# A change to a kernel

A Trainium2 kernel in raw Bass. Each change is traced through the code before it is run; then its result is given, and at the end why.

## The inputs

From the reference program:

~~~python
D_MODEL = 1024
BATCH = 1
SEQ = 512
DEPTH = 1
DEC_BATCH = 8
DEC_SEQ = 8
PAST_LEN = 1024
PAGE_SIZE = 128
HEAD_DIM = 64
ATTN_HEADS = 8
DILATED_GROUPS = ((128, 1), (512, 4), (2048, 16))
N_GROUPS = 3
ATTN_WIDTH = ATTN_HEADS * HEAD_DIM
RWKV_HEADS = 8
RWKV_WIDTH = RWKV_HEADS * HEAD_DIM
DECAY_LORA = 64
ICLR_LORA = 64
GATE_LORA = 128
D_FF = 2816
Q_BLOCK = 128
RMS_EPS = 1e-6
LN_X_EPS = 64e-5
ATTN_COLS = N_GROUPS * 3 * ATTN_WIDTH
SHIFT_SPLITS = (RWKV_WIDTH, 2 * RWKV_WIDTH, 3 * RWKV_WIDTH, 3 * RWKV_WIDTH + DECAY_LORA, 3 * RWKV_WIDTH + DECAY_LORA + ICLR_LORA)
SHIFT_COLS = 3 * RWKV_WIDTH + DECAY_LORA + ICLR_LORA + GATE_LORA
GATE_COLS = 2 * D_MODEL
IN_COLS = ATTN_COLS + SHIFT_COLS + GATE_COLS
kernel_name = 'hybrid_dilated_rwkv7_decoder_step'
~~~

The reference program's inputs, by name, type and shape:

~~~text
x_prompt: float32 [1, 512, 1024]
x_sample: float32 [8, 8, 1024]
cache_kv_w128: float32 [1, 8, 128, 2, 8, 64]
cache_kv_w512: float32 [1, 8, 512, 2, 8, 64]
cache_kv_w2048: float32 [1, 8, 1024, 2, 8, 64]
state_wkv: float32 [1, 8, 8, 64, 64]
state_shift: float32 [1, 8, 1792]
ffn1_norm: float32 [1, 1024]
ffn1_w_gate: float32 [1, 1024, 2816]
ffn1_w_up: float32 [1, 1024, 2816]
ffn1_w_down: float32 [1, 2816, 1024]
mix_norm: float32 [1, 1024]
w_in: float32 [1, 1024, 8448]
attn_q_norm: float32 [1, 3, 64]
attn_k_norm: float32 [1, 3, 64]
rwkv_mu: float32 [1, 1792]
rwkv_w0: float32 [1, 512]
rwkv_w_lora_up: float32 [1, 64, 512]
rwkv_a0: float32 [1, 512]
rwkv_a_lora_up: float32 [1, 64, 512]
rwkv_g_lora_up: float32 [1, 128, 512]
rwkv_k_k: float32 [1, 512]
rwkv_k_a: float32 [1, 512]
rwkv_r_k: float32 [1, 8, 64]
rwkv_ln_gain: float32 [1, 512]
rwkv_ln_bias: float32 [1, 512]
w_branch_attn: float32 [1, 512, 1024]
w_branch_rwkv: float32 [1, 512, 1024]
w_out: float32 [1, 1024, 1024]
ffn2_norm: float32 [1, 1024]
ffn2_w_gate: float32 [1, 1024, 2816]
ffn2_w_up: float32 [1, 1024, 2816]
ffn2_w_down: float32 [1, 2816, 1024]
~~~

## The kernel

This version passes the check below. Parts that the changes do not touch are left out, as marked.

~~~python
from contextlib import ExitStack
import numpy as np
import concourse.bass as bass
from concourse import mybir
F32 = mybir.dt.float32
F32R = mybir.dt.float32r
ALU = mybir.AluOpType
ACT = mybir.ActivationFunctionType
AX = mybir.AxisListType
D, FF = 1024, 2816
SEQ, DB, DS = 512, 8, 8
NS = DB * DS
NT = SEQ + NS
HC = NT // 2
KD = D // 128
NF = FF // 128
HALF = NF // 2
CT = 4
# ... lines 19 to 25 left out
NCH = SEQ // CH
NEG = -3.0e37
CK = (128, 512, 512)
# ... lines 29 to 63 left out
def constants():
# ... lines 65 to 88 left out
    reset[0:SEQ:CH] = 0
    reset[SEQ::DS] = 0
# ... lines 91 to 120 left out
    def __init__(self, eng, sem):
        self.eng, self.sem, self.base, self.k = eng, sem, 0, 0
    def __call__(self, ins):
        ins.then_inc(self.sem, 1)
        self.k += 1
        self.eng.wait_ge(self.sem, self.base + self.k)
    def enter(self, i, per):
        self.saved, self.per = self.base + self.k, per
        self.base, self.k = self.saved + i * per, 0
    def leave(self, count):
        assert self.k == self.per, (self.k, self.per)
        self.base, self.k = self.saved + count * self.per, 0
class Drained:
    def __init__(self, eng):
        self.eng = eng
    def __call__(self, ins):
        self.eng.drain()
def build(nc, t):
    ctx = ExitStack()
    sems = {}
    def sem(name):
        if name not in sems:
            sems[name] = ctx.enter_context(nc.semaphore(name))
# ... lines 144 to 149 stand in the diff
        rw_hi, rw_lo = sb(ctx, "rw_hi", [128, CT, NT], F32R), sb(ctx, "rw_lo", [128, CT, NT], F32R)
        rw_half = sb(ctx, "rw_half", [128, KD, NT])
        w_raw = [sb(ctx, "w_raw%d" % i, [128, W11]) for i in range(2)]
        w_hi = [sb(ctx, "w_hi%d" % i, [128, W11], F32R) for i in range(2)]
        w_lo = [sb(ctx, "w_lo%d" % i, [128, W11], F32R) for i in range(2)]
        par = sb(ctx, "par", [128, NPAR, 1])
        con = sb(ctx, "con", [128, NCONST])
        ps = ctx.enter_context(nc.psum_tensor("ps", [128, 8, 512], F32))
        with ExitStack() as c:
            hp_hi = sb(c, "hp_hi", [128, KD, NT], F32R)
        o_rw, o_at = sb(ctx, "o_rw", [128, CT, NT]), sb(ctx, "o_at", [128, CT, NT])
        beside_x = ExitStack()
        x = sb(beside_x, "x", [128, KD, NT])
        nry = sb(beside_x, "nry", [128, NT])
        def K(name, rows=128):
            o, w = KCOL[name]
            return con[0:rows, o:o + w]
        def P1(name, i=0):
            return par[:, COLS[name] + i]
        with ExitStack() as c:
            g_hi, g_lo = sb(c, "g_hi", [128, HALF, NT], F32R), sb(c, "g_lo", [128, HALF, NT], F32R)
            sg, gt = sb(c, "sg", [128, NT]), sb(c, "gt", [128, NT])
            sq_ffn = [sb(c, "sq%d" % i, [128, NT]) for i in range(2)]
            nrt_first, hf_first = sb(c, "nrt_first", [128, NT]), [sb(c, "hf_first%d" % i, [128, NT]) for i in range(2)]
        with ExitStack() as c:
# ... lines 175 to 184 stand in the diff
        with ExitStack() as c:
            LR, LM, ZZ, XX, XT = ([sb(c, "%s%d" % (n, h), [128, 512]) for h in range(2)]
                                  for n in ("lraw", "lmask", "zz", "xx", "xt"))
            PR = [sb(c, "praw%d" % i, [128, NT]) for i in range(2)]
            UR, UK = sb(c, "u_r", [128, NT]), sb(c, "u_k", [128, NT])
            UW, UG = sb(c, "u_wa", [128, NT]), sb(c, "u_g", [128, NT])
            SW, AA, CC, CX = (sb(c, n, [128, NT]) for n in ("sw", "aa", "cum", "cumx"))
            EP, EM, TT = (sb(c, n, [128, NT]) for n in ("exp_p", "exp_m", "tmp"))
            FM = early[:, 0:5 * NT].rearrange("p (a n) -> p a n", a=5)
            KA, BH, KH, RH, UV = (FM[:, i] for i in range(5))
            TOK = sb(c, "tok", [128, 4, 4, 128])
            MV, UU, XTK = (early[:, 5 * NT + 512 * i:5 * NT + 512 * (i + 1)].rearrange("p (t n) -> p t n", t=4) for i in range(3))
            ST = early[:, 5 * NT + 1536:5 * NT + 1536 + (NCH + 1) * DH].rearrange("p (c n) -> p c n", n=DH)
            XK, W1, GG = sb(c, "xk", [128, 512]), sb(c, "w1", [128, 4, 128]), sb(c, "gg", [128, 2, 4, 128])
            LO = [sb(c, "lora%d" % i, [128, 128]) for i in range(2)]
            SH, SH0 = sb(c, "sh", [128, SHT, 9]), sb(c, "sh0", [128, SHT, DB])
            GL, CEN = sb(c, "gl", [128, 512]), sb(c, "centring", [128, 128])
            with ExitStack() as c1:
                hp_lo = sb(c1, "hp_lo", [128, KD, NT], F32R)
            BN = sb(c, "bonus", [128, CT, NT])
            GS = [sb(c, "gate_out%d" % i, [128, NT]) for i in range(2)]
            SV, SVP = sb(c, "sv", [128, CT, 5, NS]), sb(c, "svp", [128, CT, DB])
        with ExitStack() as c:
            work = sb(c, "work", [128, 4, NT])
            asq, art = (work[:, 0], work[:, 2]), work[:, 3]
            SB = work[:, :, :].rearrange("p a n -> p (a n)")[:, 0:NKEY]
            VT, VR = sb(c, "vtok", [128, 4, 128]), sb(c, "vres", [128, 2, 4, 128])
            QP = sb(c, "qperm", [128, SEQ])
            VS = sb(c, "vsam", [64, 3, 128])
            PB = sb(c, "probs", [128, 2, 2, 512])
            VP = PB[:, 0].rearrange("p h (r n) -> p (h r) n", r=2)
# ... lines 216 to 221 stand in the diff
            KV = [sb(c, "kv%d" % i, [128, 1152]) for i in range(DB)]
            OS = sb(c, "osam", [128, 256])
            ON = work[:, :, :].rearrange("p a n -> p (a n)")[:, 1792:2304].rearrange("p (n d) -> p n d", n=4)
            nmx, lsum, rsum = (sb(c, n, [128, 2, 2]) for n in ("nmx", "lsum", "rsum"))
            smx, sls, gap = (sb(c, n, [128, 1]) for n in ("smx", "sls", "gap"))
        def flat(a):
            return a[:, :, :].rearrange("p t n -> p (t n)")
        SLR, SLM, SZZ, SXX, SXT, SNK, SMK, SNB, SMV, SW1 = (a[0:64, :] for a in (
            LR[0], LM[0], ZZ[0], XX[0], XT[0], LM[1], ZZ[1], LR[1], XX[1], XT[1]))
        SUU = flat(W1)[0:64]
        TOS = [a[0:64, 0:512] for a in (CC, CX, EM, EP)]
        SPREAD = [[a[0:64, 0:512] for a in p] for p in ((UR, UK), (PR[0], PR[1]))]
        SXK, SU0 = XK[:, 0:256], SW[:, 0:256]
        SST = TOK[:, :, :, :].rearrange("p a t n -> p a (t n)")
        unit_done, hi_done, lo_done = sem("unit_done"), sem("hi_done"), sem("lo_done")
        loaded = [sem("w_loaded_even"), sem("w_loaded_odd")]
        evac = [sem("set0_evacuated"), sem("set1_evacuated")]
        def bank2(b):
            return ps[:, b:b + 2, 0:HC]
        def two(a):
            return a.rearrange("p (c n) -> p c n", c=2)
        def load_unit(sp, P, par_, src, words):
# ... lines 244 to 246 left out
        def split_hi(act, P, par_, words):
            act.wait_ge(loaded[par_], 16 * (P + 1))
            if not (isinstance(P, int) and P == 0):
                act.wait_ge(unit_done, 2 * P - 1 + par_)
            nc.scalar.activation(w_hi[par_][:, 0:words], w_raw[par_][:, 0:words], ACT.Copy).then_inc(hi_done, 1)
            act.drain()
        def split_lo(pool, P, par_, words):
            pool.wait_ge(hi_done, 2 * P + par_ + 1)
            for i in range(4):
                c = slice(words // 4 * i, words // 4 * (i + 1))
                last = nc.gpsimd.tensor_tensor(w_lo[par_][:, c], w_raw[par_][:, c], w_hi[par_][:, c].bitcast(F32), ALU.subtract)
            last.then_inc(lo_done, 1)
        def unit_wait(pe, P, par_):
            pe.wait_ge(lo_done, 2 * P + par_ + 1)
            if not (isinstance(P, int) and P == 0):
                pe.wait_ge(evac[par_], P)
        def unit_slice(par_, a_hi, a_lo, kw, k, nk, b):
            wk = slice(kw * 128, (kw + 1) * 128)
            for w, a, first, end in ((w_hi, a_hi, True, False), (w_hi, a_lo, False, False), (w_lo, a_hi, False, True)):
                for c in range(2):
                    last = nc.tensor.matmul(ps[:, b + c, 0:HC], w[par_][:, wk], a[:, k, c * HC:(c + 1) * HC],
                                            start=(first and k == 0), stop=(end and k == nk - 1))
            return last
        def three_pass(par_, a_hi, a_lo, k0, nk, b, ready=None):
            for k in range(nk):
                if ready is not None and k >= ready[2]:
                    nc.tensor.wait_ge(sem(ready[0]), ready[1] + k + 1)
                last = unit_slice(par_, a_hi, a_lo, k0 + k, k, nk, b)
            return last
        def unit(pe, P, par_, a_hi=h_hi, a_lo=h_lo, nk=KD, ready=None):
            unit_wait(pe, P, par_)
            three_pass(par_, a_hi, a_lo, 0, nk, 2 * par_, ready).then_inc(unit_done, 1)
        def barrier(eng, n):
            eng.drain().then_inc(sem("phases_over"), 1)
            eng.wait_ge(sem("phases_over"), 3 * n)
# ... lines 282 to 288 left out
        def rsqrt_dve(own, dve, count, src, ry, rt, i, view=two):
# ... lines 290 to 295 left out
            own(nc.vector.scalar_tensor_tensor(ry, rt, 1.5, ry, ALU.subtract, ALU.mult))
# ... lines 297 to 303 left out
        H_HI, H_LO = (h_hi, hp_hi, h_hi, h_hi), (h_lo, hp_lo, h_lo, h_lo)
# ... lines 305 to 335 left out
        def splits_and_squares(act, m, P0, words):
            def some(j, w):
                for q in range(2):
                    split_hi(act, P0 + j + 1, q, w)
                    act.wait_ge(evac[q], P0 + j + 1)
# ... lines 341 to 345 left out
        def h_high(act, s, k):
            act.wait_ge(sem("hf_ready"), 8 * s + k + 1)
            nc.scalar.activation(H_HI[s][:, k, :], HF[s][k % 2], ACT.Copy).then_inc(sem("h_hi_ready"), 1)
            act.drain()
        def h_low(dve, s, k):
            dve.wait_ge(sem("h_hi_ready"), 8 * s + k + 1)
            nc.vector.tensor_tensor(H_LO[s][:, k, :], HF[s][k % 2], H_HI[s][:, k, :].bitcast(F32), ALU.subtract)\
# ... lines 353 to 385 left out
        def ffn_pe(pe, f, P0):
# ... lines 387 to 407 left out
            unit_wait(pe, P0, 0)
            for k in range(KD):
# ... lines 410 to 414 left out
                last = unit_slice(0, h_hi, h_lo, k, k, KD, 0)
            last.then_inc(unit_done, 1)
# ... lines 417 to 421 left out
        def ffn_act(act, f, P0):
            def pair(P, j, words, G):
                act.wait_ge(evac[0], P + 1)
# ... lines 425 to 429 left out
                nc.scalar.activation(g_hi[:, j, :], gt[:, :], ACT.Copy).then_inc(sem("g_hi_ready"), 1)
# ... lines 431 to 452 left out
        def ffn_dve(dve, f, P0):
            def up(half):
                with dve.Fori(0, HALF) as j:
                    P, G = P0 + 15 * half + j, HALF * (2 * f + half) + j
                    dve.wait_ge(unit_done, 2 * P + 1)
                    nc.vector.scalar_tensor_tensor(two(sg[:, :]), bank2(0), back(0), two(nry[:, :]), ALU.mult, ALU.mult).then_inc(evac[0], 1)
                    dve.drain()
                    dve.wait_ge(unit_done, 2 * P + 2)
                    nc.vector.scalar_tensor_tensor(two(gt[:, :]), bank2(2), back(0), two(nry[:, :]), ALU.mult, ALU.mult).then_inc(evac[1], 1)
# ... lines 462 to 466 left out
                    nc.vector.tensor_tensor(g_lo[:, j, :], gt[:, :], g_hi[:, j, :].bitcast(F32),
                                            ALU.subtract).then_inc(sem("g_ready"), 1)
                    dve.drain()
            def added(P, k, q, last=False):
                dve.wait_ge(unit_done, 2 * P + q + 1)
                dve.wait_ge(evac[q], P)
                nc.vector.scalar_tensor_tensor(two(x[:, k, :]), bank2(2 * q), 0.5, two(x[:, k, :]), ALU.mult, ALU.add)\
                    .then_inc(sem("y_ready") if last else evac[q], 1)
                dve.drain()
                if last:
                    dve.drain().then_inc(evac[q], 1)
# ... lines 478 to 550 left out
        def rwkv_pe(pe):
            unit_wait(pe, P_RW, 0)
            for k in range(KD):
# ... lines 554 to 556 left out
                last = unit_slice(0, hp_hi, hp_lo, k, k, KD, 0)
            last.then_inc(unit_done, 1)
            unit(pe, P_RW, 1, hp_hi, hp_lo)
# ... lines 560 to 563 left out
            def fill(slices):
                nonlocal filled
                for _ in range(slices):
# ... lines 567 to 570 left out
                    if k == 0:
                        unit_wait(pe, P, q)
                    last = unit_slice(q, h_hi, h_lo, k, k, KD, 2 * q)
                    if k == KD - 1:
                        last.then_inc(unit_done, 1)
# ... lines 576 to 776 left out
        def rwkv_act(act, own):
            def take(kind, ct, n):
                P, q = rw_unit(kind, ct, n)
                e, tile = (n, 12 + n) if kind == "lora" else (2 + 3 * ct + n, 4 * n + ct)
                act.wait_ge(unit_done, units_until(P, q))
                if e >= 2:
                    act.wait_ge(sem("mixed"), e - 1)
                nc.scalar.activation(two(PR[e % 2][:, :]), bank2(2 * q), ACT.Copy).then_inc(evac[q], 1)
                act.drain()
                act.wait_ge(evac[q], P + 1)
                nc.scalar.activation(SH[:, tile, :], PR[e % 2][:, SEQ - 1:NT:DS], ACT.Copy).then_inc(sem("shift_kept"), 1)
                act.drain()
                split_hi(act, P + 1, q, W8)
            def gate_out(ct, n):
                P, q = rw_unit("gate", ct, n)
                act.wait_ge(unit_done, units_until(P, q))
                if 2 * ct + n // 2:
                    act.wait_ge(sem("gate_stored%d" % (n % 2)), 16 * (2 * ct + n // 2))
                nc.scalar.activation(two(GS[n % 2][:, :]), bank2(2 * q), ACT.Sigmoid).then_inc(evac[q], 1)
                split_hi(act, P + 1, q, W8)
                act.wait_ge(evac[q], P + 1)
                act.dma_start(t["gates"][4 * ct + n], GS[n % 2][:, :]).then_inc(sem("gate_stored%d" % (n % 2)), 16)
            def keep_shift(n):
                P, q = rw_unit("lora", 0, n)
                act.wait_ge(unit_done, units_until(P, q))
                split_hi(act, P + 1, q, W8)
                act.wait_ge(evac[q], P + 1)
                nc.scalar.activation(SH[:, 12 + n, :], PR[n][:, SEQ - 1:NT:DS], ACT.Copy).then_inc(sem("shift_kept"), 1)
# ... lines 805 to 819 left out
            for cc in range(2):
                for c2 in range(2):
# ... lines 822 to 840 left out
                    for i, a in ((0, 3), (1, 2)):
                        act.wait_ge(sem("tr_done"), 4 * ct + i + 1)
                        nc.scalar.activation(TOK[:, a].rearrange("p t n -> p (t n)"), ps[:, 4 + i, :], ACT.Copy).then_inc(sem("tok_a"), 1)
# ... lines 844 to 846 left out
                    nc.scalar.activation(SV[:, ct], FM[:, :, SEQ:NT], ACT.Copy)
                    nc.scalar.activation(SVP[:, ct], EP[:, SEQ + DS - 1:NT:DS], ACT.Copy).then_inc(sem("sv_kept"), 1)
                    act.drain()
                    act.wait_ge(sem("x_kept"), 16)
                    for h in range(2):
                        act.wait_ge(sem("mat_done%d" % h), NPROD * ct + 1)
                        nc.scalar.activation(LR[h][:, 0:256], ps[:, 4 + h, 0:256], ACT.Copy).then_inc(sem("mat_a%d" % h), 1)
                        act.drain()
                    gate_out(ct, 1)
                    for lv in range(5):
                        n = 2 + 3 * lv
                        for h in range(2):
                            act.wait_ge(sem("mat_done%d" % h), NPROD * ct + n + 1)
                            nc.scalar.activation(ZZ[h][:, 0:256], ps[:, 4 + (2 * n + h) % 4, 0:256], ACT.Copy).then_inc(sem("mat_a%d" % h), 1)
# ... lines 861 to 868 left out
                    nc.scalar.activation(MV[:, :, :].rearrange("p t n -> p (t n)"), ps[:, 6, :], ACT.Copy).then_inc(sem("mv_evac"), 1)
                    act.drain()
                    act.wait_ge(sem("xtk_done"), ct + 1)
                    nc.scalar.activation(XTK[:, :, :].rearrange("p t n -> p (t n)"), ps[:, 5, :], ACT.Copy).then_inc(sem("xtk_evac"), 1)
                    act.drain()
                    act.wait_ge(sem("w1_done"), ct + 1)
                    nc.scalar.activation(W1[:, :, :].rearrange("p t n -> p (t n)"), ps[:, 7, :], ACT.Copy).then_inc(sem("w1_evac"), 1)
# ... lines 876 to 878 left out
                    for half in range(2):
                        act.wait_ge(sem("xk_done"), 2 * ct + half + 1)
                        nc.scalar.activation(XK[:, 256 * half:256 * half + 256], ps[:, 6, 0:256], ACT.Copy).then_inc(sem("xk_evac"), 1)
# ... lines 882 to 887 left out
                    nc.scalar.activation(o_rw[:, ct, 0:SEQ], ps[:, 5, :], ACT.Copy).then_inc(sem("o_evac"), 1)
# ... lines 889 to 892 left out
        def rwkv_dve(dve, own):
# ... lines 894 to 900 left out
            def mix(kind, ct, n, out):
# ... lines 902 to 904 left out
                dve.wait_ge(evac[q], P + 1)
                V.tensor_tensor(out[:, 1:SEQ], p[:, 0:SEQ - 1], p[:, 1:SEQ], ALU.subtract)
                V.tensor_scalar(out[:, 0:1], p[:, 0:1], -1.0, None, ALU.mult)
                s, so = (a[:, SEQ:NT].rearrange("p (b t) -> p b t", t=DS) for a in (p, out))
                V.tensor_tensor(so[:, :, 1:DS], s[:, :, 0:DS - 1], s[:, :, 1:DS], ALU.subtract)
                own(V.tensor_tensor(so[:, :, 0], SH0[:, tile, :], s[:, :, 0], ALU.subtract))
                V.scalar_tensor_tensor(out, out, mu, p[:, :], ALU.mult, ALU.add).then_inc(sem("mixed"), 1)
                dve.drain()
            def lora_rooted(n):
                P, q = rw_unit("lora", 0, n)
                dve.wait_ge(unit_done, units_until(P, q))
                V.tensor_tensor(two(PR[n][:, :]), bank2(2 * q), two(nry[:, :]), ALU.mult).then_inc(evac[q], 1)
# ... lines 917 to 932 left out
            for cc in range(2):
                for c2 in range(2):
# ... lines 935 to 940 left out
                    V.tensor_tensor(CX[:, :], CC[:, :], SW[:, :], ALU.subtract).then_inc(sem("cum_ready"), 1)
                    dve.drain()
                    own(V.tensor_scalar(BH, AA[:, :], 1.0, P1("ka", ct), ALU.subtract, ALU.mult))
# ... lines 944 to 1035 left out
                    for ch in range(NCH):
                        e, T = ch % 2, ch // 2
                        if ch:
                            dve.wait_ge(sem("ds_done"), (NCH - 1) * ct + ch)
                        V.tensor_scalar(ST[:, ch + 1, :], ps[:, IN_BANK[e], 64 * T:64 * T + 64], EP[:, 64 * ch + 63:64 * ch + 64], None,
                                        ALU.mult).then_inc(sem("st_ready"), 1)
                        dve.drain()
                    dve.wait_ge(sem("w1_evac"), ct + 1)
                    for h in range(2):
                        dve.wait_ge(sem("u_done"), 2 * ct + h + 1)
                        V.tensor_tensor(UU[:, :, rows_of(h)], ps[:, 6 + h, 0:256].rearrange("p (t n) -> p t n", n=DH),
                                        W1[:, :, rows_of(h)], ALU.add).then_inc(sem("u_ready"), 1)
                        dve.drain()
                    if ct + 1 < CT:
                        mix("mix", ct + 1, 1, UK[:, :])
                        dve.wait_ge(sem("sv_kept"), ct + 1)
                        mix("mix", ct + 1, 2, UV)
        HEADS = [(ct, h) for ct in range(CT) for h in range(2)]
        def hc(ct, h):
            return slice(128 * ct + 64 * h, 128 * ct + 64 * h + 64)
        def mc(ct, h):
            return slice(256 * h + 64 * ct, 256 * h + 64 * ct + 64)
        def rw_unit_of(i):
# ... lines 1059 to 1064 stand in the diff
                if j % 2 == 0 and k == 0:
                    unit_wait(pe, P, q)
                    Pb, qb = rw_unit_of(j // 2 - 1) if j else at_unit(CT - 1, 8)
                    pe.wait_ge(evac[qb], Pb + 1)
                elif k == 0:
                    pe.wait_ge(sem("rw_half_evac"), j // 2 + 1)
                if j == 0:
                    pe.wait_ge(sem("o_split"), k + 1)
                last = unit_slice(q, rw_hi, rw_lo, 4 * (j % 2) + k, k, 4, FBANK)
                if k == 3:
                    last.then_inc(unit_done if j % 2 else sem("half_done"), 1)
            def fill(slices):
                for _ in range(slices if of == CT else 0):
                    half_unit(state[0] // 4, state[0] % 4)
                    state[0] += 1
                for _ in range(0 if of == CT else slices):
                    n, k = state[0] // KD, state[0] % KD
                    P, q = at_unit(of, n)
                    if k == 0:
                        unit_wait(pe, P, q)
                        if of or n:
                            Pb, qb = at_unit(of, n - 1)
                            pe.wait_ge(evac[qb], Pb + 1)
                    last = unit_slice(q, h_hi, h_lo, k, k, KD, FBANK)
                    if k == KD - 1:
                        last.then_inc(unit_done, 1)
# ... lines 1091 to 1209 left out
        def ln_cols(a):
            return a[:, 0:SEQ]
        def ln_out(i):
            return o_rw[:, i, 0:SEQ] if i < CT else o_rw[:, :, SEQ:NT]
        def ln_view(a, i):
            return a[:, 0:SEQ] if i < CT else a[:, 0:CT * NS].rearrange("p (c n) -> p c n", c=CT)
# ... lines 1216 to 1226 left out
        def ln_gate(pe, i):
            pe.wait_ge(sem("rsqrt_read"), RS_FIN + i + 1)
            for ct in ([i] if i < CT else range(CT)):
                c = slice(0, SEQ) if i < CT else slice(SEQ, NT)
# ... lines 1231 to 1244 left out
        def ln_scale(dve, own, i):
# ... lines 1246 to 1248 left out
            if i < CT:
                V.scalar_tensor_tensor(out, ln_view(ps[:, 2, :], i), P1("lng", i), ry, ALU.mult, ALU.mult).then_inc(sem("ln_scaled"), 1)
                dve.drain()
                own(V.scalar_tensor_tensor(out, out, P1("lnb", i), BN[:, i, 0:SEQ], ALU.add, ALU.add))
            else:
# ... lines 1254 to 1259 left out
                own(V.tensor_tensor(out, out, BN[:, :, SEQ:NT], ALU.add))
# ... lines 1261 to 1264 left out
        def raw_out(act, of, n, bank):
            P, q = at_unit(of, n)
            g, kind = QKV_ORDER[n]
            act.wait_ge(unit_done, units_until(P, q))
# ... lines 1269 to 1273 left out
            nc.scalar.activation(two(QKV[:, g, kind, :]), bank2(bank), ACT.Copy).then_inc(evac[q], 1)
# ... lines 1275 to 1278 left out
        def rwsam_act(act, own):
            def take(need, out, src):
                act.wait_ge(sem("smat"), need)
                nc.scalar.activation(out, src, ACT.Copy).then_inc(sem("s_act"), 1)
                act.drain()
            nc.scalar.preload_act_table_set("natural_log_exp_and_others")
            for i in range(2):
                act.wait_ge(sem("s_tr"), i + 1)
                nc.scalar.activation(TOS[i], ps[0:64, 4 + i, :], ACT.Copy).then_inc(sem("s_tok_a"), 1)
# ... lines 1288 to 1307 left out
            nc.scalar.activation(o_rw[:, :, SEQ:NT], ps[:, 4, 0:256].rearrange("p (c n) -> p c n", c=CT), ACT.Copy)\
# ... lines 1309 to 1324 left out
        def rwsam_dve(dve, own):
# ... lines 1326 to 1378 left out
            V.tensor_tensor(o_rw[:, :, SEQ:NT], o_rw[:, :, SEQ:NT], ps[:, 5, 0:256].rearrange("p (c n) -> p c n", c=CT), ALU.add)\
# ... lines 1380 to 1430 left out
        def att_pe(pe):
            for hp in range(CT):
                state = [0]
                fill = ahead_pe(pe, hp + 1, state)
                def own_slices(n, k0, k1):
                    P, q = at_unit(hp, AHEAD + n)
                    if k0 == 0:
                        unit_wait(pe, P, q)
                        if n == 0 and hp:
                            pe.wait_ge(sem("block_scaled"), 4 * hp)
                    for k in range(k0, k1):
                        last = unit_slice(q, h_hi, h_lo, k, k, KD, OWN_BANK[n])
                    if k1 == KD:
                        last.then_inc(unit_done, 1)
# ... lines 1445 to 1456 left out
                def turn_residues():
                    pe.wait_ge(sem("v_placed"), 2 * hp + 2)
                    pe.wait_ge(sem("so_evac"), 1 + hp)
# ... lines 1460 to 1464 left out
                def turn_values():
                    P, q = at_unit(hp, 8)
                    pe.wait_ge(evac[q], P + 1)
# ... lines 1468 to 1470 left out
                    for j in range(3):
                        last = nc.tensor.transpose(ps[0:64, 7, 128 * j:128 * j + 128], QKV[:, j, 2, SEQ:NT], K("ident"))
# ... lines 1473 to 1488 left out
                if True:
                    def sample_cached(g):
                        k0 = sum(CK[:g])
                        for e in range(2):
                            for i in range(4):
                                o = slice(32 * i, 32 * i + 32)
                                last = nc.tensor.matmul(ps[o, SAMPLE_BANK[g], 0:CK[g]], QB[:, g, 2 * i + e, :],
                                                        KV[4 * e + i][:, k0:k0 + CK[g]], start=(g > 0 and e == 0), stop=(e == 1),
# ... lines 1497 to 1500 left out
                    def sample_long():
                        P, q = at_unit(hp, AHEAD + 2)
                        pe.wait_ge(evac[q], P + 1)
# ... lines 1504 to 1508 left out
                    def sample_short():
                        pe.wait_ge(sem("v_evac"), 1 + 2 * hp + 2)
                        for g in range(3):
                            nc.tensor.matmul(ps[:, SAMPLE_BANK[0], 128 + 64 * g:192 + 64 * g], QA[:, g, :], QKV[:, g, 1, SEQ:NT],
                                             start=(g == 0), stop=False, skip_group_check=True)
                        sample_cached(0)
                    def scores(n):
# ... lines 1516 to 1520 left out
                        for back in range(min(n, 1) + 1):
                            k0 = 128 * (n - back)
                            for h in range(2):
                                r, o = rows_of(h), ps[:, SBANK[h], 256 + 128 * back:384 + 128 * back]
                                nc.tensor.matmul(o, QP[r, 128 * n:128 * n + 128], QKV[r, 0, 1, k0:k0 + 128], start=True, stop=True)
# ... lines 1526 to 1601 left out
                    pe.wait_ge(sem("block_biased"), 4 * hp + 4)
                    for n in range(4):
                        last = nc.tensor.transpose(ps[:, OUT_T, 128 * n:128 * n + 128], ON[:, n, :], K("ident"))
                    last.then_inc(sem("out_turned"), 1)
                    fill(SLOTS[hp][6])
                    pe.wait_ge(sem("spt_copied"), 3 * hp + 3)
                    for i in range(DB):
                        pe.wait_ge(sem("kv_in%d" % i), 16 * (2 * hp + 2))
                    for half in range(2):
                        def out_of(i):
                            return ps[32 * i:32 * i + 16, SOUT, 128 * half:128 * half + 128]
                        def rows(i):
                            return slice(16 * (4 * half + i), 16 * (4 * half + i) + 16)
                        for k in range(9):
                            for i in range(4):
                                last = nc.tensor.matmul(out_of(i), SPT[:, k, rows(i)], KV[4 * half + i][:, 128 * k:128 * k + 128],
                                                        start=(k == 0), stop=False)
                                if k == 8:
                                    last.then_inc(sem("vc_used"), 1)
                        for g in range(3):
                            for i in range(4):
                                last = nc.tensor.matmul(out_of(i), SPT[0:64, 9 + g, rows(i)], VS[:, g, :], start=False, stop=(g == 2))
                        if half == 0:
# ... lines 1625 to 1634 stand in the diff
            own = Drained(act)
            for hp in range(CT):
                def take(of, n):
                    raw_out(act, of, n, FBANK if n < AHEAD else OWN_BANK[n - AHEAD])
                    next_hi(act, of, n)
                def square_of(i):
                    g, kind = QKV_ORDER[NORMS[i]]
                    if i >= 2:
                        act.wait_ge(sem("qk_norm"), 1 + 6 * hp + i - 1)
                    nc.scalar.activation(asq[i % 2], QKV[:, g, kind, :], ACT.Square).then_inc(sem("qk_sq"), 1)
                    act.drain()
                def guess(i):
                    act.wait_ge(sem("qk_norm"), 1 + 6 * hp + i + 1)
                    if i >= 2:
                        act.wait_ge(sem("qk_applied"), 1 + 6 * hp + i - 1)
                    rsqrt_act(own, bank2(NORM_BANK[i]), ary[i % 2], 3)
                square_of(0)
                if hp == 0:
                    next_hi(act, 0, 4)
                square_of(1)
                for n in (1, 2):
                    P, q = at_unit(hp, n)
                    act.wait_ge(evac[q], P + 1)
# ... lines 1658 to 1673 left out
                act.wait_ge(evac[q], P + 1)
# ... lines 1675 to 1677 left out
                if hp + 1 == CT:
                    for j in range(CT):
                        nc.scalar.activation(rw_hi[:, j, :], o_rw[:, j, :], ACT.Copy).then_inc(sem("o_hi_ready"), 1)
# ... lines 1681 to 1688 left out
                def turned(n):
# ... lines 1690 to 1693 left out
                    nc.scalar.activation(PT[0][:, 0:m, :].rearrange("p k n -> p (k n)"), ps[:, TBANK[0], 0:128 * m],
                                         ACT.Copy).then_inc(sem("pt_copied0"), 1)
                    act.drain()
                def sample_turned(tl):
# ... lines 1698 to 1700 left out
                    ins = nc.scalar.activation(SPT[:, 4 * tl:4 * tl + full, :].rearrange("p k n -> p (k n)"), ps[:, b, 0:128 * full], ACT.Copy)
                    if full == 1:
                        ins = nc.scalar.activation(SPT[0:64, 9:12, :].rearrange("p k n -> p (k n)"), ps[0:64, b, 128:512], ACT.Copy)
                    ins.then_inc(sem("spt_copied"), 1)
                    act.drain()
                def ahead(n):
                    if hp + 1 < CT:
                        take(hp + 1, n)
                    elif n < 4:
                        P, q = rw_unit_of(n)
                        split_hi(act, P + 1, q, W8)
                exps(0)
                act.wait_ge(sem("sample_biased"), hp + 1)
                nc.scalar.activation(SB, SB, ACT.Exp, bias=smx[:, :], accum_out=sls[:, :]).then_inc(sem("sample_exp"), 1)
                act.drain()
                exps(1)
                turned(0)
                ahead(0)
                exps(2)
                turned(1)
                exps(3)
                turned(2)
                ahead(1)
                turned(3)
# ... lines 1725 to 1733 stand in the diff
            V = nc.vector
            own = Drained(dve)
            V.memset(OS[:, :], 0.0)
            dve.drain()
            for hp in range(CT):
                if True:
                    def apply(i):
                        g, kind = QKV_ORDER[NORMS[i]]
                        rsqrt_dve(own, dve, RS_ATT + 6 * hp + i + 1, bank2(NORM_BANK[i]), ary[i % 2], art, 3)
                        a = QKV[:, g, kind, :]
                        V.scalar_tensor_tensor(a, a, P1("qg" if kind == 0 else "kg", g), ary[i % 2], ALU.mult, ALU.mult)\
                            .then_inc(sem("qk_applied"), 1)
                        dve.drain()
                    def v_place(n):
                        g = QKV_ORDER[n][0]
                        P, q = at_unit(hp, n)
                        dve.wait_ge(evac[q], P + 1)
                        V.tensor_copy(VP[:, :, :].rearrange("p r (c g j) -> p g r c j", g=2, j=32)[:, g - 1],
                                      QKV[:, g, 2, 0:SEQ].rearrange("p (c j r) -> p r c j", j=32, r=4)).then_inc(sem("v_placed"), 1)
                        dve.drain()
                    def v_out(g):
                        dve.wait_ge(sem("v_tr"), 2 * hp + (1 if g == 2 else 2))
# ... lines 1756 to 1763 left out
                    def permuted():
                        V.tensor_copy(QP[:, :].rearrange("p (n r i) -> p n r i", n=4, r=4),
                                      QKV[:, 0, 0, 0:SEQ].rearrange("p (n i r) -> p n r i", n=4, r=4)).then_inc(sem("q_permuted"), 1)
                        dve.drain()
                    def spread():
                        for h in range(2):
                            r = rows_of(h)
                            src = QKV[r, :, 0, SEQ:NT].rearrange("p g (b t) -> p g b t", t=DS)
# ... lines 1772 to 1828 left out
                    def rw_halves(j):
                        if hp + 1 < CT:
                            return
                        P, q = rw_unit_of(j // 2)
                        dve.wait_ge(sem("rw_gates_in%d" % (j // 4)), 16)
                        if j % 2:
                            dve.wait_ge(unit_done, units_until(P, q))
                        else:
                            dve.wait_ge(sem("half_done"), j // 2 + 1)
                        V.tensor_tensor(two(rw_half[:, j, :]), two(rw_half[:, j, :]), bank2(FBANK), ALU.mult)\
                            .then_inc(evac[q] if j % 2 else sem("rw_half_evac"), 1)
# ... lines 1840 to 1850 left out
                    biased(1)
                    rw_halves(0)
                    turned(0)
                    biased(2)
                    rw_halves(1)
                    scaled(0)
                    turned(1)
                    biased(3)
                    dve.wait_ge(sem("sample_exp"), hp + 1)
                    V.reciprocal(sls[:, :], sls[:, :])
                    dve.drain()
                    V.tensor_scalar(SB, SB, sls[:, :], None, ALU.mult).then_inc(sem("sp_ready"), 1)
                    dve.drain()
                    rw_halves(2)
                    scaled(1)
                    turned(2)
                    rw_halves(3)
                    scaled(2)
                    turned(3)
                    rw_halves(4)
                    scaled(3)
                    rw_halves(5)
                    dve.wait_ge(sem("out_turned"), hp + 1)
# ... lines 1874 to 1880 stand in the diff
                        r = slice(32 * e, 32 * e + 16)
                        ins = V.tensor_copy(OS[r, :], ps[r, SOUT, 0:256])
                    ins.then_inc(sem("os_ready"), 1)
                    dve.wait_ge(sem("os_tr"), hp + 1)
                    for h in range(2):
                        r = rows_of(h)
                        ins = V.tensor_copy(o_at[r, hp, SEQ:NT].rearrange("p (b t) -> p b t", t=DS),
# ... lines 1888 to 1909 stand in the diff
                    split_hi(act, P + 1, q, W8)
                act.wait_ge(sem("mrg_ready"), 1 + j + 1)
                nc.scalar.activation(m_hi[:, j, :], MG[j % 2][:, :], ACT.Copy).then_inc(sem("m_hi_ready"), 1)
                act.drain()
# ... lines 1914 to 1923 stand in the diff
                dve.drain()
            for j in range(KD):
                P, q = at_half_of(j // 2)
                dve.wait_ge(sem("at_gates_in%d" % (j // 2 > 0)), 16)
                if j % 2:
                    dve.wait_ge(unit_done, units_until(P, q))
                else:
                    dve.wait_ge(sem("half_done"), 4 + j // 2 + 1)
                ins = V.tensor_tensor(two(MG[j % 2][:, :]), two(GI[:, j, :]), bank2(2 * (j % 4)), ALU.mult)
                if j % 2:
                    ins.then_inc(evac[q], 1)
                dve.drain()
                V.tensor_tensor(MG[j % 2][:, :], MG[j % 2][:, :], rw_half[:, j, :], ALU.add).then_inc(sem("mrg_ready"), 1)
                dve.drain()
                if j:
                    low(j - 1)
            low(KD - 1)
            dve.wait_ge(sem("x_back"), 16)
            for k in range(KD):
                q, P = k % 2, P_OUT + k // 2
                dve.wait_ge(unit_done, 2 * P + q + 1)
                V.tensor_tensor(two(x[:, k, :]), two(x[:, k, :]), bank2(2 * q), ALU.add).then_inc(evac[q], 1)
                dve.drain()
# ... lines 1947 to 1950 left out
                        add_square(dve, 2, k - 1)
            h_low(dve, 3, KD - 1)
            add_square(dve, 2, KD - 1)
        block = ctx.enter_context(nc.Block())
        own_act, own_dve = sem("act_own_steps"), sem("dve_own_steps")
        from_one = {"pe": ("kc_used", "lora_done", "qk_norm"),
                    "act": ("o_evac",),
                    "dve": ("v_evac", "so_evac", "qk_applied", "m_ready", "mrg_ready")}
        def begin(eng, which):
            for name in from_one[which]:
                eng.drain().then_inc(sem(name), 1)
        @block.tensor
        def _(pe):
            begin(pe, "pe")
            pe.drain().then_inc(sem("vc_used"), DB)
            ffn_pe(pe, 0, P_FFN1)
            pe.drain().then_inc(sem("phases_over"), 1)
            rwkv_pe(pe)
            barrier(pe, 2)
            first = [0]
            fill = ahead_pe(pe, 0, first)
            rwsam_pe(pe, fill)
            assert first[0] == AHEAD * KD
# ... lines 1974 to 1980 stand in the diff
        @block.scalar
        def _(act):
            begin(act, "act")
            own = Own(act, own_act)
            for i in range(XL):
                act.dma_start(x[:, 2 * i:2 * i + 2, :], t["xT"][:, 2 * i:2 * i + 2, :]).then_inc(sem("x_loaded%d" % i), 16)
                if i == 0:
                    act.dma_start(con[:, 0:CFIRST], t["con"][:, 0:CFIRST]).then_inc(sem("con_loaded"), 16)
                    act.dma_start(par[:, :, 0], t["par"]).then_inc(sem("con_loaded"), 16)
            act.dma_start(con[:, CFIRST:NCONST], t["con"][:, CFIRST:NCONST]).then_inc(sem("masks_loaded"), 16)
            first_act(act, own)
            ffn_act(act, 0, P_FFN1)
            barrier(act, 1)
            rwkv_act(act, own)
            barrier(act, 2)
            rwsam_act(act, own)
            barrier(act, 3)
            att_act(act)
            barrier(act, 4)
            merge_act(act)
            nc.scalar.preload_act_table_set("natural_log_exp_and_others")
            root_act(act, own, 2)
            ffn_act(act, 1, P_FFN2)
            barrier(act, 5)
        @block.vector
        def _(dve):
# ... lines 2007 to 2010 left out
            barrier(dve, 1)
            rwkv_dve(dve, own)
            barrier(dve, 2)
            rwsam_dve(dve, own)
            barrier(dve, 3)
            att_dve(dve)
            barrier(dve, 4)
# ... lines 2018 to 2020 left out
            barrier(dve, 5)
        @block.gpsimd
        def _(pool):
# ... lines 2024 to 2029 left out
            for j in range(CT):
                pool.wait_ge(sem("o_hi_ready"), j + 1)
                nc.gpsimd.tensor_tensor(rw_lo[:, j, :], o_rw[:, j, :], rw_hi[:, j, :].bitcast(F32), ALU.subtract).then_inc(sem("o_split"), 1)
# ... lines 2033 to 2037 left out
        def _(sp):
# ... lines 2039 to 2044 left out
            sp.wait_ge(sem("phases_over"), 3 * 1)
# ... lines 2046 to 2060 left out
            sp.wait_ge(sem("phases_over"), 3 * 2)
# ... lines 2062 to 2067 left out
            sp.wait_ge(sem("phases_over"), 3 * 3)
# ... lines 2069 to 2072 left out
            for hp in range(CT):
# ... lines 2074 to 2092 left out
                if hp + 1 == CT:
                    P, q = at_unit(hp, 8)
                    sp.wait_ge(unit_done, units_until(P, q))
# ... lines 2096 to 2104 left out
            sp.wait_ge(sem("phases_over"), 3 * 4)
# ... lines 2106 to 2121 left out
            sp.wait_ge(sem("phases_over"), 3 * 5)
# ... lines 2123 to 2132 left out
def kernel(**inputs):
# ... lines 2134 to 2202 left out
    kv_p = [kv[g, max(0, SEQ - GROUPS[g][0]):SEQ][None, None] for g in range(3)]
    kv_s = [np.concatenate([r["cache_out%d" % g].reshape(DB, -1, 2, 8, DH), kv[g, SEQ:].reshape(DB, DS, 2, 8, DH)], axis=1)[None]
# ... lines 2205 to 2208 left out
    return (y[:SEQ][None], y[SEQ:].reshape(DB, DS, D), *kv_p, wkv_p, sh[None, :1], *kv_s, wkv_s, sh[None, 1:])
~~~

## The check

Each version is built for the chip and then run in the instruction-level simulator with its race detector on. The run must end, and the outputs must be finite and agree with the reference within bounds. A version can fail by a data race, a semaphore race, a deadlock, NaN or inf, wrong values, a read of memory that it has not written, or a refusal by the build. The simulator fills memory that was never written with NaN and refuses most reads of bytes that still belong to an earlier tile.

## Change 1, to the kernel above

~~~diff
--- before.py
+++ after.py
@@ -144,6 +144,7 @@
         return sems[name]
     def sb(c, name, shape, dt=F32):
         return c.enter_context(nc.sbuf_tensor(name, shape, dt))
+    O_LO_AT = 4 * NT + 512 + 1024 + SEQ + 3 * 128 + 2048 + 2 * 512 + 12 * 128
     with ctx:
         with ExitStack() as c:
             h_hi, h_lo = sb(c, "h_hi", [128, KD, NT], F32R), sb(c, "h_lo", [128, KD, NT], F32R)
@@ -175,10 +176,12 @@
             nrt = sb(c, "nrt", [128, NT])
             hf = [sb(c, "hf%d" % i, [128, NT]) for i in range(2)]
         with ExitStack() as c:
-            o_hi, o_lo = sb(c, "o_hi", [128, CT, NT], F32R), sb(c, "o_lo", [128, CT, NT], F32R)
-            m_hi, m_lo = sb(c, "m_hi", [128, KD, NT], F32R), sb(c, "m_lo", [128, KD, NT], F32R)
+            m_hi = sb(c, "m_hi", [128, KD, NT], F32R)
             GI = sb(c, "gate_in", [128, KD, NT])
+            sb(c, "beside_masks", [128, O_LO_AT - 2 * KD * NT + CT * NT])
+            m_lo = sb(c, "m_lo", [128, KD, NT], F32R)
             sA, sR, mA = (sb(c, n, [128, NT]) for n in ("sig_a", "sig_r", "mrg"))
+        o_hi = hp_hi[:, 0:CT, :]
         beside_x.close()
         QKV = sb(ctx, "qkv", [128, 3, 3, NT])
         early = QKV[:, :, :, :].rearrange("p g k n -> p (g k n)")
@@ -216,6 +219,8 @@
             ary = (work[:, 1], PB[:, 1].rearrange("p h n -> p (h n)")[:, 0:NT])
             PT = [sb(c, "pt%d" % h, [128, 4, 128]) for h in range(2)]
             SPT = sb(c, "spt", [128, 12, 128])
+            with ExitStack() as c1:
+                o_lo = sb(c1, "o_lo", [128, CT, NT], F32R)
             MSK, MSC = sb(c, "amask", [128, NMASK]), sb(c, "amask_scaled", [128, 2, 512])
             QB = sb(c, "qblk", [128, 3, DB, 32])
             QA = sb(c, "qall", [128, 3, 128])
@@ -1059,6 +1064,23 @@
             return P_MRG + i // 2, i % 2
         def at_half_of(i):
             return P_MRG + 2 + i // 2, i % 2
+        def att_half(pe, i, half, k0, k1):
+            P, q = at_half_of(i)
+            if half == 0 and k0 == 0:
+                unit_wait(pe, P, q)
+            for k in range(k0, k1):
+                if i == 0 and half == 0:
+                    pe.wait_ge(sem("o_split"), CT + k + 1)
+                last = unit_slice(q, o_hi, o_lo, 4 * half + k, k, 4, 2 * ((2 * i + half) % 4))
+            if k1 == CT:
+                last.then_inc(unit_done if half else sem("half_done"), 1)
+        def att_high(act, k):
+            nc.scalar.activation(o_hi[:, k, :], o_at[:, k, :], ACT.Copy).then_inc(sem("o_hi_ready"), 1)
+            act.drain()
+        def att_low(dve, k):
+            dve.wait_ge(sem("o_hi_ready"), CT + k + 1)
+            nc.vector.tensor_tensor(o_lo[:, k, :], o_at[:, k, :], o_hi[:, k, :].bitcast(F32), ALU.subtract).then_inc(sem("o_split"), 1)
+            dve.drain()
         def ahead_pe(pe, of, state):
             def half_unit(j, k):
                 P, q = rw_unit_of(j // 2)
@@ -1625,10 +1647,17 @@
                             fill(SLOTS[hp][7])
                     last.then_inc(sem("so_done"), 1)
                     fill(SLOTS[hp][8])
+                    if hp + 1 == CT:
+                        P, q = rw_unit_of(3)
+                        pe.wait_ge(evac[q], P + 1)
+                        att_half(pe, 0, 0, 0, CT - 1)
                     pe.wait_ge(sem("os_ready"), hp + 1)
                     for e in range(2):
                         last = nc.tensor.transpose(ps[:, SOUT_T, 128 * e:128 * e + 128], OS[:, 128 * e:128 * e + 128], K("ident"))
                     last.then_inc(sem("os_tr"), 1)
+                    if hp + 1 == CT:
+                        pe.drain().then_inc(sem("phases_over"), 1)
+                        att_half(pe, 0, 1, 0, CT - 1)
                     fill(SLOTS[hp][9])
                     assert state[0] == sum(SLOTS[hp])
         def att_act(act):
@@ -1725,9 +1754,15 @@
                 sample_turned(0)
                 sample_turned(1)
                 ahead(2)
+                if hp + 1 == CT:
+                    act.wait_ge(sem("o_split"), CT)
+                    for k in range(CT - 1):
+                        att_high(act, k)
                 sample_turned(2)
                 ahead(3)
                 ahead(4)
+            act.wait_ge(sem("so_evac"), 1 + CT)
+            att_high(act, CT - 1)
             act.wait_ge(sem("far_v_stored"), 16 * CT)
             act.wait_ge(sem("kv_stored"), 32 * CT)
         def att_dve(dve):
@@ -1874,7 +1909,12 @@
                     V.tensor_copy(o_at[:, hp, 0:SEQ].rearrange("p (n i r) -> p n r i", n=4, r=4),
                                   ps[:, OUT_T, :].rearrange("p (n r i) -> p n r i", n=4, r=4))
                     dve.drain()
+                    if hp + 1 == CT:
+                        att_low(dve, 0)
                     rw_halves(6)
+                    if hp + 1 == CT:
+                        att_low(dve, 1)
+                        att_low(dve, 2)
                     rw_halves(7)
                     dve.wait_ge(sem("so_done"), hp + 1)
                     for e in range(4):
@@ -1888,22 +1928,22 @@
                                             ps[r, SOUT_T, 0:256].rearrange("p (b n) -> p b n", n=32)[:, :, 8 * h:8 * h + 8])
                     ins.then_inc(sem("so_evac"), 1)
                     dve.drain()
+                    if hp + 1 == CT:
+                        att_low(dve, CT - 1)
         MG = (mA, sR)
         def merge_pe(pe):
-            for i in range(4):
-                P, q = at_half_of(i)
-                unit_wait(pe, P, q)
-                three_pass(q, o_hi, o_lo, 0, 4, 2 * (2 * i % 4), ("o_split", CT, 0)).then_inc(sem("half_done"), 1)
-                three_pass(q, o_hi, o_lo, 4, 4, 2 * ((2 * i + 1) % 4)).then_inc(unit_done, 1)
+            for half in range(2):
+                att_half(pe, 0, half, CT - 1, CT)
+            pe.wait_ge(sem("so_evac"), 1 + CT)
+            for i in range(1, 4):
+                for half in range(2):
+                    att_half(pe, i, half, 0, CT)
             unit(pe, P_OUT, 0, m_hi, m_lo, ready=("m_ready", 1, 0))
             unit(pe, P_OUT, 1, m_hi, m_lo)
             with pe.Fori(1, 4) as j:
                 for q in range(2):
                     unit(pe, P_OUT + j, q, m_hi, m_lo)
         def merge_act(act):
-            for k in range(CT):
-                nc.scalar.activation(o_hi[:, k, :], o_at[:, k, :], ACT.Copy).then_inc(sem("o_hi_ready"), 1)
-                act.drain()
             for j in range(KD):
                 if j % 2:
                     P, q = at_half_of(j // 2)
@@ -1914,10 +1954,6 @@
             splits_and_squares(act, 2, P_OUT, W8)
         def merge_dve(dve, own):
             V = nc.vector
-            for k in range(CT):
-                dve.wait_ge(sem("o_hi_ready"), CT + k + 1)
-                V.tensor_tensor(o_lo[:, k, :], o_at[:, k, :], o_hi[:, k, :].bitcast(F32), ALU.subtract).then_inc(sem("o_split"), 1)
-                dve.drain()
             def low(j):
                 dve.wait_ge(sem("m_hi_ready"), j + 1)
                 V.tensor_tensor(m_lo[:, j, :], MG[j % 2][:, :], m_hi[:, j, :].bitcast(F32), ALU.subtract).then_inc(sem("m_ready"), 1)
@@ -1974,7 +2010,6 @@
             pe.drain().then_inc(sem("phases_over"), 1)
             pe.wait_ge(sem("rw_out"), CT + 1)
             att_pe(pe)
-            barrier(pe, 4)
             merge_pe(pe)
             ffn_pe(pe, 1, P_FFN2)
             barrier(pe, 5)
~~~

### Trace

1. Hunks in order.
 - A host constant `O_LO_AT` is added.
 - The merge scope becomes `m_hi`, `GI`, pad `beside_masks`, `m_lo`, `sA`/`sR`/`mA`. `o_hi` becomes a view of `hp_hi`.
 - `o_lo` is placed in the attention scope after `SPT`, under `MSK`.
 - `att_half`, `att_high` and `att_low` are new. They touch `o_split`, `o_hi_ready`, `half_done`, `unit_done` and banks 0 to 7.
 - `att_pe` gains parts of half units 0 and 1 for hp=3 and an early `phases_over` increment.
 - `att_act` gains the highs and `att_dve` the lows.
 - The merge functions lose those parts, and `barrier(pe, 4)` goes.

2. What does `hp_hi[:, 0:CT, :]` lie over? `hp_hi` (8·NT words) is freed just before `o_rw, o_at` (4·NT each), so slices 0..3 are exactly `o_rw` and slices 4..7 are `o_at`. The printed late reads of `o_rw` are the `rw_hi` copies on ACT and Pool's `rw_lo` subtraction, which increments `o_split`. ACT does `act.wait_ge(sem("o_split"), CT)` before `att_high(0)`, so all four Pool reads are over. `o_at` is untouched. The view keeps F32R, and ACT Copy writes it as before.

3. Does `att_high(2)` read a finished `o_at[:, 2]`? Its sample part is written by DVE at the end of hp=2. ACT has by then passed `sample_biased >= 4`, raised in hp=3. If DVE raises it (its line is left out), that is later on the same drained queue. `att_high(3)` waits `so_evac >= 5`: 1 from `begin` plus 4 turns. That holds.

4. Counts. `o_hi_ready`: 4 for rw, then 5..8, and `att_low(k)` waits 4+k+1. `o_split`: Pool gives 1..4. DVE's first needs `o_hi_ready` 5, which follows ACT's wait for `o_split` 4, so the two incrementers cannot mix. PE waits 5, 6, 7 for k=0..2 and 8 for k=3. `half_done`: rw gives 4, then half (0,0) gives 5 when k1 == CT, and DVE waits 4+0+1. `unit_done` rises at half 1. These agree.

5. Can PE, ACT and DVE block each other? PE, after `fill(SLOTS[hp][8])`, waits evac of unit 3, raised by `rw_halves(7)`. DVE reaches that after `att_low(0..2)`, which need ACT's highs. ACT reaches those after `ahead(2)` and `o_split` 4. `ahead(2)` waits for rw unit 2, done at half j=5. PE needs that filled before DVE's `rw_halves(5)`, which precedes the `out_turned` wait. `sample_turned(2)` follows the highs with no wait on DVE's lows in between. `unit_wait(P_MRG+2, 0)` needs the weights split by `ahead(2)`, already issued. Pool's surrounding order is left out. No cycle shows.

6. `phases_over`. PE's fourth increment replaces the barrier's. It follows the `os_tr` transposes, behind `os_ready`, which DVE raises after barrier 3, so it cannot meet the target of 9. Target 12 still needs ACT and DVE. PE's fifth needs FFN2 work by both. Sound.

7. PSUM. Half (0,0) uses banks 0,1 and half (0,1) banks 2,3. All ACT reads ended before `spt_copied` 3·hp+3, and DVE's through `rw_halves(7)` are covered by the evac wait. Only `SOUT` and `SOUT_T` are live. Their numbers are left out. The later `pe.wait_ge(sem("so_evac"), 1 + CT)` stands before banks 4..7, which fits both lying there. The open accumulation in banks 0..3 keeps its written-bits, since `first_mm` clears only its own bank (the Trainium skill, "PSUM — Partial Sum Buffer").

8. Is `o_lo` where the pad is? The merge scope opens above `x` (8·NT) and `nry` (NT). The attention scope opens above `qkv` (9·NT) at the same base. So both start at one address B. Attention in words: work 2304, VT 2816, VR 3840, QP 4352, VS 4736, PB 6784, PT 7808, SPT 9344. `O_LO_AT` = 9344, so `o_lo` is 9344..11648. Merge: `m_hi` 0..4608, `GI` 4608..9216, pad of 9344−9216+2304 = 2432 up to 11648, `m_lo` 11648..16256, `sA` to 16832, `sR` to 17408, `mA` to 17984. The pad covers `o_lo`.

9. Does `att_low(0)` overwrite live attention data? It runs after `out_turned` and lies over `MSK`, `MSC` and perhaps `QB`, `QA`. The masks were used for biasing, and `QB`/`QA` were read by earlier PE matmuls, which complete in order. `KV`, still read by PE, begins at 11520+NMASK. It is clear if NMASK is at least 128, which is left out but very likely.

10. After PE's early signal, may others write what PE still reads? PE reads `o_hi`, `o_lo` and weights. `GI` and `m_hi` end at 9216, below `o_lo`. The `GI` load lines are left out. If it is after target 12, PB, PT and SPT are dead because PE drained.

11. Which tensors of other scopes share addresses with the moved `m_hi` and `m_lo`? The scope before it starts at B too: `nrt` 0..576 and `hf` 576..1728. The FFN scope: g_hi 6336, g_lo 12672, sg 13248, gt 13824, `sq_ffn` 13824..14976, `nrt_first` to 15552, `hf_first` 15552..16704. In the old layout o_hi/o_lo held 0..4608, m_hi 4608..9216, m_lo 9216..13824 and GI 13824..18432. So `hf` lay on dead `o_hi`, and `sq_ffn` and `hf_first` lay on dead `GI`. None touched `m_hi` or `m_lo`.

12. New overlaps: `hf` is on `m_hi[1..2]`, `sq_ffn` on `m_lo[3..5]`, and `hf_first` on `m_lo[6..7]` and the start of `sA`.

13. Are these written while PE still reads m? The merge's last loop adds `x[k]` after unit k of P_OUT. It is interleaved with `add_square(dve, 2, k - 1)` and closes with `h_low(dve, 3, KD - 1)`. So `HF[3][k % 2]` and the squares of step 2 are produced per k, beside the output projection. At k=1, say, `x[0]` is complete, its square and gained copy are formed, and PE runs units 1 to 7, each reading all eight slices of `m_hi` and `m_lo`. No wait holds the writer until unit 7 ends.

14. Which buffers serve? The `HF` and square tables are in left-out lines. The printed tensors by those names are `hf`, `hf_first` and `sq_ffn`, and each now lies on m. Only a choice such as `sA`, `sR`, `mA` or `GI` for both would escape. The diff alters no such table. `nrt` alone would be harmless if used only after the last unit.

15. Weighing. Semaphore counts, PSUM order and the `o_hi`/`o_lo` placement hold on the printed lines. The riskiest place is the moved `m_hi`/`m_lo` under the next norm's scratch. If step 3's `HF` is `hf` or `hf_first`, or the squares go to `sq_ffn`, an ACT or DVE write meets PE's reads of m with no order, and the race detector would stop there before wrong values show. The deciding table is unseen, so this is likely rather than certain. The forecast is a data race.

Verdict before the run: it fails with a data race (chance of passing: 42 in 100).

### Result

The version passed the check.

## Why change 1 passed

A near version failed with a data race:

~~~text
RaceCondition: Single-core race (core 0)
WRITE(h_hi) without proper synchronization with prior op READ(rw_hi) which is PE instruction #9935, but this WRITE is only synchronized with PE instructions through #9922.
Prior Instruction I-8391 :  PE Matmult out=[dt.float32@ps_set:[[4096, 128], [1, 288]]] in=[dt.float32r@rw_hi_set:[[2304, 128], [1, 288]], dt.float32r@w_lo1_set:[[1408, 128], [1, 128]]] start_tensor_calc=False stop_tensor_calc=False tile_size=(128, 128) tile_position=(0, 0) 
Current Instruction I-11385 : ACT Activation out=[dt.float32r@h_hi_set:[[4608, 128], [1, 576]]] in=[dt.float32@o_at_set:[[2304, 128], [1, 576]], 0, 1, 0] func=ActivationFunctionType.Copy  update:S[o_hi_ready]++1
~~~

From that version to this one:

~~~diff
--- before.py
+++ after.py
@@ -145,4 +145,5 @@
     def sb(c, name, shape, dt=F32):
         return c.enter_context(nc.sbuf_tensor(name, shape, dt))
+    O_LO_AT = 4 * NT + 512 + 1024 + SEQ + 3 * 128 + 2048 + 2 * 512 + 12 * 128
     with ctx:
         with ExitStack() as c:
@@ -176,7 +177,10 @@
             hf = [sb(c, "hf%d" % i, [128, NT]) for i in range(2)]
         with ExitStack() as c:
-            m_hi, m_lo = sb(c, "m_hi", [128, KD, NT], F32R), sb(c, "m_lo", [128, KD, NT], F32R)
+            m_hi = sb(c, "m_hi", [128, KD, NT], F32R)
             GI = sb(c, "gate_in", [128, KD, NT])
+            sb(c, "beside_masks", [128, O_LO_AT - 2 * KD * NT + CT * NT])
+            m_lo = sb(c, "m_lo", [128, KD, NT], F32R)
             sA, sR, mA = (sb(c, n, [128, NT]) for n in ("sig_a", "sig_r", "mrg"))
+        o_hi = hp_hi[:, 0:CT, :]
         beside_x.close()
         QKV = sb(ctx, "qkv", [128, 3, 3, NT])
@@ -216,4 +220,6 @@
             PT = [sb(c, "pt%d" % h, [128, 4, 128]) for h in range(2)]
             SPT = sb(c, "spt", [128, 12, 128])
+            with ExitStack() as c1:
+                o_lo = sb(c1, "o_lo", [128, CT, NT], F32R)
             MSK, MSC = sb(c, "amask", [128, NMASK]), sb(c, "amask_scaled", [128, 2, 512])
             QB = sb(c, "qblk", [128, 3, DB, 32])
@@ -1066,13 +1072,13 @@
                 if i == 0 and half == 0:
                     pe.wait_ge(sem("o_split"), CT + k + 1)
-                last = unit_slice(q, h_hi, h_lo, 4 * half + k, k, 4, 2 * ((2 * i + half) % 4))
+                last = unit_slice(q, o_hi, o_lo, 4 * half + k, k, 4, 2 * ((2 * i + half) % 4))
             if k1 == CT:
                 last.then_inc(unit_done if half else sem("half_done"), 1)
         def att_high(act, k):
-            nc.scalar.activation(h_hi[:, k, :], o_at[:, k, :], ACT.Copy).then_inc(sem("o_hi_ready"), 1)
+            nc.scalar.activation(o_hi[:, k, :], o_at[:, k, :], ACT.Copy).then_inc(sem("o_hi_ready"), 1)
             act.drain()
         def att_low(dve, k):
             dve.wait_ge(sem("o_hi_ready"), CT + k + 1)
-            nc.vector.tensor_tensor(h_lo[:, k, :], o_at[:, k, :], h_hi[:, k, :].bitcast(F32), ALU.subtract).then_inc(sem("o_split"), 1)
+            nc.vector.tensor_tensor(o_lo[:, k, :], o_at[:, k, :], o_hi[:, k, :].bitcast(F32), ALU.subtract).then_inc(sem("o_split"), 1)
             dve.drain()
         def ahead_pe(pe, of, state):
@@ -1750,4 +1756,5 @@
                 ahead(2)
                 if hp + 1 == CT:
+                    act.wait_ge(sem("o_split"), CT)
                     for k in range(CT - 1):
                         att_high(act, k)
~~~

The riskiest access is `att_high` for slices 0 to 2. ACT writes `o_hi` while PE still works on the rw half units. In the near version the target was `h_hi`. That tensor is freed just before `rw_hi, rw_lo` and `rw_half` are allocated, so `h_hi[:, 0:4]` shares bytes with `rw_hi`. ACT knew PE's progress only through #9922, while matmul #9935 still had to read `rw_hi` with `w_lo1`. It is likely part of the last rw unit, because `ahead(2)` waits only for unit 2. This is the race in the message.

Here `o_hi = hp_hi[:, 0:CT, :]` lies over `o_rw` instead. Its late readers are ACT's own `rw_hi` copies and Pool's `rw_lo` subtractions, each of which waits for its copy through `o_hi_ready`. `act.wait_ge(sem("o_split"), CT)` therefore covers the four copies and all four Pool reads, and PE does not read `o_rw` then in any printed line.

`o_lo` had to leave `h_lo` too, whose bytes are those of `rw_half`, still needed by the merge (that fault: not run). It now lies at words 9344 to 11648, over the masks already used, and the pad carries `m_lo` past it. The deciding rule is the checker's: a write to shared bytes needs a wait that covers another engine's earlier read. The layout comes from the code and the need for a wait from the message.

On a chip. No chip run of this version is shown, and a pass in the simulator leaves that open.

The trace in hindsight. Step 13 went wrong, and step 15 built the forecast on it. From `HF[3][k % 2]` and `add_square(dve, 2, k - 1)` it inferred scratch inside `m_hi` or `m_lo`, by assuming that the tables select `hf`, `hf_first` or `sq_ffn`. Step 14 itself granted that `sA`, `sR`, `mA` or `GI` would escape, and the printed code supports that reading. `sA` is allocated in the merge scope with no printed use. `GI` has no printed reader after the gate products.

The name match was no evidence of use at this stage, and the run reported no such conflict. The overlaps of step 12 are correct arithmetic, but no unordered access was shown for any of them. The sum in step 8 (9344 and 11648) recounts correctly.

Step 2 closed the access that decides this case with the right line. No step asked what else `h_hi` and `rw_hi` share, though that was not needed for this version.

To carry over. When an early write is moved onto bytes of a freed tensor, list every tensor allocated over those bytes and find the wait or explicit drain that covers each one's last reader. An address overlap counts as a fault only once a use at that stage is shown.
